# A change to a kernel

A Trainium2 kernel in raw Bass. Each change is traced through the code before it is run; then its result is given, and at the end why.

## The inputs

From the reference program:

~~~python
D_MODEL = 1024
BATCH = 1
SEQ = 256
DEPTH = 2
N_MIXERS = 2
N_A_LAYERS = (DEPTH + 1) // 2
N_B_LAYERS = DEPTH // 2
DA_HEADS = 8
DA_HEAD_DIM = 64
DA_V_DIM = 2 * DA_HEAD_DIM
Q_BLOCK = 128
REL_BUCKETS = 32
REL_MAX_EXACT = REL_BUCKETS // 2
REL_MAX_DIST = 128
SGU_CHUNK = 128
SGU_WIDTH = D_MODEL
SGU_GROUPS = 8
SGU_GROUP_DIM = SGU_WIDTH // SGU_GROUPS
D_FF = 2816
N_MOD = 9
EPS = 1e-6
NEG_INF = -1e30
NEG_INF_2 = -1e30
HG_HEADS = 8
HG_DK = 128
HG_DV = D_MODEL // HG_HEADS
HG_CHUNK = 64
NSA_HEADS = 16
NSA_KV = 4
NSA_GROUP = NSA_HEADS // NSA_KV
NSA_HD = D_MODEL // NSA_HEADS
CMP_LEN = 32
CMP_STRIDE = 16
SEL_LEN = 64
SEL_TOPK = 16
WINDOW = 512
Q_BLOCK_2 = 32
FORCED_SCORE = 1e4
CONV_W = 3
_drawn_inputs = setup_inputs
def setup_inputs(seed=0):
    out = dict(first_inputs(seed))
    for name, value in second_inputs(seed + 1).items():
        if name != "x":
            out[name + "_2"] = value
    return out
def setup_inputs(seed=0):
    import zlib
    import numpy as np
    out = dict(_drawn_inputs(seed))
    spreads = {}
    factors = {'attn_q_norm': 3.136,
     'attn_k_norm': 3.774,
     'attn_lq2': 7.289,
     'attn_lk2': 5.095,
     'sgu_ln_g': 3.271,
     'sgu_ln_b': 8.0,
     'norm_mix_2': 4.391,
     'norm_ffn_2': 6.942,
     'final_norm_2': 8.887,
     'hg_gnorm_2': 8.0,
     'nsa_cmp_pe_2': 35.663,
     'ffn_conv_b_2': 8.0}
    for name, (base, spread) in spreads.items():
        noise = np.random.default_rng([zlib.crc32(name.encode()), seed]).standard_normal(out[name].shape)
        drawn = base * np.exp(spread * noise) if base else spread * noise
        out[name] = __import__('jax').numpy.asarray(drawn.astype(out[name].dtype))
    for name, factor in factors.items():
        out[name] = (out[name] * factor).astype(out[name].dtype)
    return out
~~~

## The kernel

This version passes the check below. Parts that the changes do not touch are left out, as marked.

~~~python
import math
from contextlib import ExitStack
import numpy as np
import concourse.bass as bass
from concourse import mybir
F32 = mybir.dt.float32
F32R = mybir.dt.float32r
U32 = mybir.dt.uint32
I32 = mybir.dt.int32
ALU = mybir.AluOpType
ACT = mybir.ActivationFunctionType
AX = mybir.AxisListType.X
P = 128
SEQ = 256
NT = SEQ // P
D = 1024
KB = D // P
# ... lines 18 to 21 left out
RAW = 6
SPL = 3
WARM = 8
# ... lines 25 to 32 left out
NSA_HEADS = 16
NSA_KV = 4
NSA_HPG = NSA_HEADS // NSA_KV
NSA_HD = 64
CMP_LEN = 32
CMP_STRIDE = 16
NC = (SEQ - CMP_LEN) // CMP_STRIDE + 1
FAR = 1e32
FFN_SLABS = 3 * FI
PHASES = ["F0", "A", "F1", "F2", "G", "F3", "H", "C0", "N", "C1"]
SLABS_OF = {"A": 16, "G": 12, "H": 20, "N": 15}
BASE = {}
_n = 0
for _p in PHASES:
    BASE[_p] = _n
    _n += SLABS_OF.get(_p, FFN_SLABS)
FFNS = [p for p in PHASES if p[0] in "FC"]
V2 = 2 * N_MOD
MODS = {"F0": (0, 1, 2), "A": (3, 4, 5), "F1": (6, 7, 8), "F2": (9, 10, 11), "G": (12, 13, 14),
# ... lines 52 to 58 stand in the diff
        OPND[_p + "o"] = len(OPND)
# ... lines 60 to 67 left out
def build(nc, T, out):
    phases = PHASES
    nslabs = sum(SLABS_OF.get(p, FFN_SLABS) for p in phases)
    with ExitStack() as ctx:
        def sb(name, cols, dt=F32):
            return ctx.enter_context(nc.sbuf_tensor(name, [P, cols], dt))
        def sem(name):
            return ctx.enter_context(nc.semaphore(name))
# ... lines 76 to 79 left out
        ada_acc = sb("ada_acc", D)
# ... lines 81 to 98 left out
        def view(a, b):
            return work[:, a:b]
# ... lines 101 to 127 left out
        first_bias = small[:, 56:60]
        dacc = ctx.enter_context(nc.psum_tensor("dacc", [P, NT * D], F32))
        up = ctx.enter_context(nc.psum_tensor("up", [P, 2 * 512], F32))
        misc = ctx.enter_context(nc.psum_tensor("misc", [P, 2 * 512], F32))
        def bank(t, j):
            return t[:, j * 512:(j + 1) * 512]
# ... lines 134 to 154 left out
        S = {n: sem(n) for n in names}
        hi_done, lo_done, slab_used = S["hi_done"], S["lo_done"], S["slab_used"]
# ... lines 157 to 159 left out
            def link(ins):
                count[0] += 1
                ins.then_inc(s, 1)
                eng.wait_ge(s, count[0])
# ... lines 164 to 194 left out
            return T["ffn_w_up_2"][l][:, 0:DFF], T["ffn_w_up_2"][l][:, DFF:2 * DFF], T["ffn_w_down_2"][l]
# ... lines 196 to 202 stand in the diff
                n += KB
# ... lines 204 to 207 left out
        def x_before(norm):
            i = norm_list.index(norm)
            return x_count(phases[i - 1]) if i else KB
        def after(p):
            return BASE[p] + SLABS_OF.get(p, FFN_SLABS) + 1
        def normed_count(p):
            return KB * (phases.index(p) + 1)
# ... lines 215 to 221 stand in the diff
            o = (4 + int(p[1])) * P + 22 * w + 2 * i + j
# ... lines 223 to 226 left out
        gate_first, up_first = view(5120, 5632), view(5632, 6144)
        RW = SEQ + 2
# ... lines 229 to 235 left out
        qT = view(0, 2048)
# ... lines 237 to 258 left out
        ks_t, kw_t, kc_t, vc_t = (view(2048 + 512 * j, 2560 + 512 * j) for j in range(4))
        vs_sb, vw_sb = view(4096, 4608), view(4608, 5120)
        w1_sb = [view(5120 + 2048 * j, 7168 + 2048 * j) for j in range(2)]
        w2_sb = [view(9216 + 64 * j, 9280 + 64 * j) for j in range(2)]
        n_prob = [view(5120 + 768 * j, 5888 + 768 * j) for j in range(3)]
        n_pt = [view(7424 + 768 * j, 8192 + 768 * j) for j in range(2)]
        gates = view(9344, 9440)
        kc2 = view(9440, 9500)
        vc_sb = view(9504, 9760)
# ... lines 268 to 274 stand in the diff
        def col_slab(w, c0):
            v = w[:, c0:c0 + 256].rearrange("(k p) n -> p k n", p=P)
            return [(lambda t, a=a: t.rearrange("p (k n) -> p k n", k=KB)[:, 4 * a:4 * a + 4, :],
                     v[:, 4 * a:4 * a + 4, :]) for a in range(2)]
# ... lines 279 to 281 left out
        def mixer_slabs(p):
# ... lines 283 to 290 left out
            if p == "H":
                w = T["hg_w_in_2"][0]
                return ([col_slab(w, (1024 + 256 * m) % 2048) for m in range(8)]
                        + [row_slab(w[:, 2048:3072], m) for m in range(4)]
                        + [col_slab(w, 3072 + 256 * m) for m in range(4)]
# ... lines 296 to 302 stand in the diff
                    c0 = ((m // 2) * 2 * NSA_HPG + g * NSA_HPG + 2 * (m % 2)) * NSA_HD
# ... lines 304 to 310 stand in the diff
                for g in range(2):
                    r0 = ((m // 2) * 2 * NSA_HPG + g * NSA_HPG + 2 * (m % 2)) * NSA_HD
                    src.append((lambda t, g=g: t[g * 64:(g + 1) * 64, :].rearrange("p (b n) -> p b n", b=2),
                                wo[r0:r0 + P, :].rearrange("(b r) n -> r b n", b=2)))
# ... lines 315 to 321 stand in the diff
        PE_MIX, ACT_MIX, DVE_MIX = {}, {}, {}
        ab_banks = [bank(up, 0), bank(up, 1)] + [bank(dacc, j) for j in range(4)]
        sgu_banks = [bank(up, 0), bank(up, 1), bank(dacc, 0), bank(dacc, 1)]
        last_banks = [bank(up, 0), bank(up, 1), bank(dacc, 0), bank(dacc, 1)]
        nsa_banks = [bank(up, 0), bank(up, 1), bank(misc, 0), bank(misc, 1)] + [bank(dacc, j) for j in range(4)]
# ... lines 327 to 340 left out
        def act_head_squares(act, inst, first, src):
            for j in range(src.shape[1] // P):
# ... lines 343 to 345 left out
                o = 512 + (n % 4) * P
# ... lines 347 to 353 stand in the diff
                if m == 0:
                    pe.wait_ge(S["mod_done"], left_vector("A") + 1)
                if m >= 2:
                    pe.wait_ge(S["rs_done"], m - 1)
                pe.matmul(bank(misc, m % 2), pair_ones[:, :], sq_sb[m % 2], start=True, stop=True).then_inc(S["ss_done"], 1)
# ... lines 359 to 417 left out
        def act_attention(act, link, split_hi, split_hi_next, head_norm, gain_root_row):
# ... lines 419 to 441 left out
            def exps(h):
                act.wait_ge(S["maxed"], h + 1)
                for j, (o, n) in enumerate(((0, SEQ), (3 * P, SEQ), (SEQ, P), (3 * P + SEQ, P))):
                    s = prob[h % 3][:, o:o + n]
                    last = act.activation(s, s, ACT.Exp, bias=nmax[:, 4 * (h % 3) + j:4 * (h % 3) + j + 1],
                                          accum_out=sums[:, 4 * (h % 3) + j:4 * (h % 3) + j + 1])
                    last.then_inc(S["expd"], 1)
            def probs_back(h):
                act.wait_ge(S["turned_p"], h + 1)
                act.copy(attn[h % 3], bank(dacc, h % 2)[:, 0:3 * P]).then_inc(S["p_done"], 1)
            def result(h):
                act.wait_ge(S["pv_done"], h + 1)
                act_head_squares(act, 0, 2 * h, bank(dacc, 2 + h % 2)[:, 0:SEQ])
                act.copy(qT[:, h * SEQ:(h + 1) * SEQ], bank(dacc, 2 + h % 2)[:, 0:SEQ]).then_inc(S["o_done"], 1)
# ... lines 456 to 462 left out
            head_norm(0, head_gain)
# ... lines 464 to 470 stand in the diff
                a = lam_in[:, P * i:P * i + 64]
# ... lines 472 to 476 left out
            def scale_qk(m):
                dve.wait_ge(S["rs_done"], m + 1)
                link(dve.reciprocal(rs_sb[m % 2], rs_sb[m % 2]))
                dst = (qT, kT)[m // 4][:, (m % 4) * 512:(m % 4 + 1) * 512]
# ... lines 481 to 527 left out
            for m in range(1, 3):
                split_lo(b + 12 + m + 2)
# ... lines 530 to 536 stand in the diff
                row_product(b + m, operand_stat(m), m == 0, m == 3, normed_count("G") - KB + 2 * m + 2)
# ... lines 538 to 542 left out
            pe.wait_ge(S["mod_done"], left_vector("G") + 1)
# ... lines 544 to 563 left out
        def act_gating(act, link, split_hi, split_hi_next, head_norm, gain_root_row):
            b = BASE["G"]
            for m in range(9):
# ... lines 567 to 572 left out
                if m == 6:
                    act.wait_ge(S["ln_stats"], 1)
                    var = bn_out.rearrange("p (t s) -> p t s", s=2)[:, :, 1]
                    act.activation(var, var, ACT.Sqrt, bias=eps_col).then_inc(S["ln_sqrt"], 1)
                if m >= 5:
                    act.wait_ge(slab_used, b + m)
                    act.activation(qT[:, (m - 5) * 512:(m - 4) * 512], sgu_banks[m - 5],
                                   ACT.Gelu).then_inc(S["gelu_done"], 1)
            for c in range(4):
                act.wait_ge(S["gated"], c + 1)
                act.copy(operand_hi[:, c * 512:(c + 1) * 512], qT[:, c * 512:(c + 1) * 512]).then_inc(S["gated_hi"], 1)
# ... lines 584 to 590 stand in the diff
                for h in range(2):
                    link(dve.bn_stats(bn[:, 6 * h:6 * h + 6], vg_sb[:, t * D + 512 * h:t * D + 512 * (h + 1)]))
# ... lines 593 to 647 left out
        def hgrn_pool_levels(pool):
            for n in range(4 * len(LEVELS)):
                a, w, m, f = level_halves(n)
                o = slice(a * 512, (a + 1) * 512)
                for h, t in ((0, kT), (1, qT)):
                    pool.wait_ge(S["level_exp"], 2 * n + h + 1)
# ... lines 654 to 660 stand in the diff
                if m >= 6:
# ... lines 662 to 726 left out
        def act_hgrn(act, link, split_hi, split_hi_next, head_norm, gain_root_row):
# ... lines 728 to 764 left out
            for n in range(4 * len(LEVELS)):
# ... lines 766 to 769 left out
                src = f(b_sb[:, a * 512:(a + 1) * 512], 1) if m == P else f(t, 1)
# ... lines 771 to 779 left out
            head_norm(1, cols[:, 2 * P + 97:2 * P + 98])
# ... lines 781 to 787 stand in the diff
            link(dve.tensor_tensor(lb_tmp[:, 0:8], l0, lb_tmp[:, 16:24], ALU.subtract))
# ... lines 789 to 887 left out
        def nsa_head(n):
            bb, f = n // 2, n % 2
# ... lines 890 to 894 left out
# ... lines 895 to 901 stand in the diff
# ... lines 902 to 911 left out
            for n in range(NSA_HEADS):
                bb, f, _, _, slope = nsa_head(n)
                link(pool.tensor_scalar(cb[:, f, :, bb, :], cd, -slope, None, ALU.mult))
            link(pool.memset(late_row, 1.0))
# ... lines 916 to 962 stand in the diff
            def scores(n):
                bb, f, p, _, _ = nsa_head(n)
                r = slice(64 * f, 64 * f + 64)
                if n >= 2:
                    pe.wait_ge(S["nb_done"], n - 1)
# ... lines 968 to 974 stand in the diff
# ... lines 975 to 988 left out
            def values(n):
# ... lines 990 to 994 left out
                pe.matmul(o, vc_sb[0:NC, p * P:(p + 1) * P], c_pt[n % 2][0:NC, :], start=True, stop=False,
                          skip_group_check=True)
                for br, v in enumerate((vs_sb, vw_sb)):
                    pt = n_pt[n % 2][:, br * 3 * P:(br + 1) * 3 * P]
                    pe.matmul(o, v[:, p * P:(p + 1) * P], pt[:, 0:SEQ], start=False, stop=False, skip_group_check=True)
# ... lines 1000 to 1042 stand in the diff
                    s = n_prob[n % 3][:, o:o + w]
                    i = 4 * (n % 3) + j
                    act.activation(s, s, ACT.Exp, bias=n_nmax[:, i:i + 1],
                                   accum_out=n_sums[:, i:i + 1]).then_inc(S["nexp_done"], 1)
            def probs_back(n):
                act.wait_ge(S["npt_pe"], n + 1)
                if n >= 2:
                    act.wait_ge(S["npv_pe"], n - 1)
                act.copy(n_pt[n % 2], dacc[:, 0:768])
                act.copy(c_pt[n % 2][0:NC, :], dacc[0:NC, 768:1024]).then_inc(S["npt_done"], 1)
            def result(n):
                bb, f, _, _, _ = nsa_head(n)
                r = slice(64 * f, 64 * f + 64)
                act.wait_ge(S["npv_pe"], n + 1)
                act.copy(qT[r, bb * SEQ:(bb + 1) * SEQ],
                         bank(dacc, 2 + n % 2)[r, 0:SEQ]).then_inc(S["no_done"], 1)
                if n % 4 == 3:
# ... lines 1060 to 1078 stand in the diff
                w = windows[q].rearrange("p (l f b n) -> p l f b n", f=2, b=2, n=NC)
                o = 3 * P + a * CMP_LEN + q * CMP_STRIDE
                dve.wait_ge(S["nk_done"], a + 1)
                if a:
                    dve.wait_ge(S["hid_pe"], q + 1)
                for f in range(2):
                    r = slice(64 * f, 64 * f + 64)
                    for blk in range(2):
                        ins = dve.tensor_tensor(w[r, :, f, blk, :], src[r, blk, q:q + NC, :].rearrange("p n s -> p s n"),
# ... lines 1088 to 1118 stand in the diff
                    for t in range(NT):
                        c = c_sum[:, (f * NT + t) * KB:(f * NT + t + 1) * KB].rearrange("p (g h) -> p g h", g=2)
# ... lines 1121 to 1126 left out
            def bias_and_max(n):
# ... lines 1128 to 1134 left out
                early = pr[:, 512:768].rearrange("p (r k) -> p r k", r=2)
# ... lines 1136 to 1142 stand in the diff
                dve.tensor_reduce(m[:, 2:4], late, AX, ALU.max, negate=True).then_inc(S["nmax_done"], 1)
            def scale(n):
# ... lines 1145 to 1157 left out
            def operand_rest(c):
                o = slice(c * 512, (c + 1) * 512)
# ... lines 1160 to 1165 stand in the diff
                if n == 0:
# ... lines 1167 to 1177 stand in the diff
            return view(8192, 9216) if v == 1 else ada_acc
# ... lines 1179 to 1187 left out
        def ada_load(eng, v, k, it=0, source=None):
# ... lines 1189 to 1199 left out
        def _(sp):
# ... lines 1201 to 1252 left out
            for i, name in enumerate(("attn_lq1", "attn_lk1", "attn_lq2", "attn_lk2")):
                sp.dma_start(lam_in[:, 64 * i:64 * i + 64], T[name].to_broadcast([P, 64])).then_inc(S["lam_in"], 16)
            sp.dma_start(rel_tab[0:HEADS, :], T["rel_bias"].rearrange("b h -> h b"),
# ... lines 1256 to 1261 stand in the diff
                        sp.dma_start(dst, bass.AP(tensor=rel_dram.tensor, offset=rel_dram.offset + o,
                                                  ap=[[HEADS * REL_W - 1, P], [REL_W, HEADS], [1, n]])).then_inc(S["rel_in"], 16)
                if p == "G":
                    sp.dma_start(ws_raw.rearrange("p (g s) -> p g s", g=8),
                                 T["sgu_w_s"][0].rearrange("g t s -> t g s")).then_inc(S["ws_in"], 16)
                    sp.dma_start(bs_row[0:1, :], T["sgu_b_s"][0:1].rearrange("a g t -> a (g t)")).then_inc(S["bs_in"], 16)
                    for dst, src in ((ln_g_row, T["sgu_ln_g"]), (ln_b_row, T["sgu_ln_b"])):
                        sp.dma_start(dst, src.to_broadcast([P, D])).then_inc(S["bs_in"], 16)
                if p == "N":
                    for a in range(2):
                        for g in range(2):
                            sp.dma_start(w1_sb[a][64 * g:64 * g + 64, :].rearrange("p (l f) -> p l f", f=64),
                                         T["nsa_cmp_w1_2"][0][a].rearrange("(l d) f -> d l f", d=64)).then_inc(S["w1_in"], 16)
                        sp.dma_start(w2_sb[a][0:64, :], T["nsa_cmp_w2_2"][0][a]).then_inc(S["w1_in"], 16)
            for p in phases:
                if p in FFNS:
                    ffn(p)
# ... lines 1279 to 1285 stand in the diff
                sp.wait_ge(hi_done, nslabs + 1)
            for t in range(NT):
                sp.wait_ge(S["out_scaled"], 2 * t + 2)
                sp.dma_start(out[0, t * P:(t + 1) * P, :], out_rows[:, t * D:(t + 1) * D]).then_inc(S["stored"], 16)
            sp.wait_ge(S["stored"], 32)
        @block.gpsimd
        def _(pool):
# ... lines 1293 to 1329 left out
            for p in phases:
# ... lines 1331 to 1335 left out
                if p in FFNS:
                    if p in FIRST_VEC:
# ... lines 1338 to 1343 stand in the diff
                            for k in range(KB):
                                ada_load(pool, v + 1, k, it, w[u // n][k * P:(k + 1) * P, bass.ds(it * D + (u % n) * D, D)])
# ... lines 1346 to 1362 left out
        def _(pe):
            def slab_ready(s, it=0):
                pe.wait_ge(lo_done, s + 1 + RAW * it)
# ... lines 1366 to 1369 left out
            def col_product(s, dst, first_of=None):
                if first_of is not None:
                    first_product(s, dst, first_of)
                    return
                sl = (slab(hi, s, SPL), slab(lo, s, SPL))
                for k in range(KB):
                    for b in range(2):
                        last = three(dst[:, b * SEQ:(b + 1) * SEQ], [t[:, k * SEQ + b * P:k * SEQ + (b + 1) * P] for t in sl],
                                     [op_k(t, k) for t in (operand_hi, operand_lo)], k == 0 and b == 0, k == KB - 1)
                last.then_inc(slab_used, 1)
# ... lines 1380 to 1432 left out
            def token_product(s, dst, c0, w):
                for t in range(NT):
                    for k in range(KB):
                        last = three(dst[:, t * w:(t + 1) * w],
                                     [op_k(o, k)[:, t * P:(t + 1) * P] for o in (operand_hi, operand_lo)],
                                     [slab(o, s, SPL)[:, k * SEQ + c0:k * SEQ + c0 + w] for o in (hi, lo)],
                                     k == 0, k == KB - 1)
                last.then_inc(slab_used, 1)
# ... lines 1441 to 1459 left out
            def ada_sum(v, it=0):
                pe.wait_ge(S["ada_step"], KB * (v + 1) + KB * it)
                if v >= 1:
                    pe.wait_ge(S["mod_done"], v + it)
                for k in range(KB):
                    last = pe.matmul(bank(misc, 1)[:, k:k + 1], acc_of(v)[:, k * P:(k + 1) * P], ones[:, 0:1],
                                     start=True, stop=True, skip_group_check=True)
                last.then_inc(S["ada_summed"], 1)
            def keep_warm(o, n):
                for _ in range(n):
                    pe.matmul(o[:, 0:P], ones[:, :], ident[:, :], start=True, stop=True, skip_group_check=True)
# ... lines 1471 to 1500 left out
            def ffn(p):
# ... lines 1502 to 1523 left out
                if p in raw_first:
                    pe.wait_ge(S["up_scaled"], raw_first.index(p) + 1)
                down(0, start=True)
                ups(2)
                down(1)
# ... lines 1529 to 1539 stand in the diff
            pe.transpose(bank(misc, 0)[:, 0:2 * KB], c_rows[0:2 * KB, :], ident[0:2 * KB, 0:2 * KB]).then_inc(S["c_psum"], 1)
# ... lines 1541 to 1556 left out
            spread(misc[:, SEQ:2 * SEQ], rstd).then_inc(S["spread"], 1)
            ada_sum(1)
            for p in phases:
                if p != phases[0] and p not in raw_first:
                    norm(p)
                if p in FFNS:
# ... lines 1563 to 1569 stand in the diff
                    last = pe.transpose(last_banks[2 * t + k // 4][:, (k % 4) * P:(k % 4 + 1) * P],
# ... lines 1571 to 1574 left out
        def _(act):
            link = chain(act, S["act_chain"])
            def split_hi(s, it=0):
                if s >= nslabs:
                    return
                act.wait_ge(raw_full[s % RAW], 32 * (s // RAW + 1) + 32 * it)
                if s >= SPL:
                    act.wait_ge(slab_used, s - SPL + 1 + RAW * it)
                for take, put in split_views(s):
                    last = act.copy(put(slab(hi, s, SPL)), take(slab(raw, s, RAW)))
                last.then_inc(hi_done, 1)
# ... lines 1586 to 1633 left out
            def ffn(p):
                b = BASE[p]
                conv = p[0] == "C"
                def first_silu():
# ... lines 1638 to 1642 left out
                    for j in range(2):
# ... lines 1644 to 1649 left out
                        act.activation(gate_first[:, o], gate_first[:, o], ACT.Identity,
# ... lines 1651 to 1657 stand in the diff
                    u = count_up(p, i)
                    act.wait_ge(slab_used, s + 1 + RAW * it)
                    if u:
                        act.wait_ge(S["prod_done"], u + 2 * it)
                    if not conv:
                        act.activation(silu_sb, bank(up, 0), ACT.Silu).then_inc(S["silu_done"], 1)
# ... lines 1664 to 1676 left out
                def iteration(i, it=0, ahead=False):
                    a = b + 3 * i - 1
                    if not ahead:
                        split_hi(a + 2, it)
                    silu(a, i, it)
                    split_hi(a + 3, it)
                    conv_silu(i, it)
                    split_hi(a + 4, it)
                    hidden_hi(i, it)
# ... lines 1686 to 1725 left out
        def _(dve):
            link = chain(dve, S["dve_chain"])
            def split_lo(s, it=0):
                if s >= nslabs:
                    return
                dve.wait_ge(hi_done, s + 1 + RAW * it)
                for take, put in split_views(s):
                    last = dve.tensor_tensor(put(slab(lo, s, SPL)), take(slab(raw, s, RAW)),
                                             put(slab(hi, s, SPL)).bitcast(F32), ALU.subtract)
                last.then_inc(lo_done, 1)
# ... lines 1736 to 1768 left out
            def mod_vector(v, it=0):
                dve.wait_ge(S["ada_summed"], v + 1 + it)
                if isinstance(it, int):
                    o, b = modcol[:, v * KB:(v + 1) * KB], cols[:, v * KB:(v + 1) * KB]
                else:
                    o, b = modcol[:, bass.ds(it * KB + v * KB, KB)], cols[:, bass.ds(it * KB + v * KB, KB)]
                dve.tensor_tensor(o, bank(misc, 1)[:, 0:KB], b, ALU.add).then_inc(S["mod_done"], 1)
# ... lines 1776 to 1813 left out
            def first_scaled(p, m):
                row = rstd_row[:, :].unsqueeze(1).to_broadcast([P, 2, SEQ])
                dve.wait_ge(slab_used, BASE[p] + m + 1)
                dve.tensor_copy(first_bias[:, 2 * m:2 * m + 2], first_banks(m, SEQ, 1).rearrange("p b n -> p (b n)"))
                dve.tensor_tensor((gate_first, up_first)[m].rearrange("p (b n) -> p b n", b=2), first_banks(m, 0, SEQ), row,
                                  ALU.mult).then_inc(S[("gate_scaled", "up_scaled")[m]], 1)
# ... lines 1820 to 1827 left out
                dve.scalar_tensor_tensor(block, block, gain, gain_row[:, :], ALU.mult, ALU.mult).then_inc(S["x_done"], 1)
# ... lines 1829 to 1876 left out
            def ffn(p):
# ... lines 1878 to 1947 left out
                iteration(2, 0, v, 4, (2, 1, 1))
# ... lines 1949 to 1960 stand in the diff
                link(dve.reciprocal(head_ms, head_ms))
# ... lines 1962 to 2000 left out
            for p in phases:
                norm(p)
# ... lines 2003 to 2009 stand in the diff
# ... lines 2010 to 2023 left out
~~~

## The check

Each version is built for the chip and then run in the instruction-level simulator with its race detector on. The run must end, and the outputs must be finite and agree with the reference within bounds. A version can fail by a data race, a semaphore race, a deadlock, NaN or inf, wrong values, a read of memory that it has not written, or a refusal by the build. The simulator fills memory that was never written with NaN and refuses most reads of bytes that still belong to an earlier tile.

## Change 1, to the kernel above

~~~diff
--- before.py
+++ after.py
@@ -52,7 +52,7 @@
         "F3": (15, 16, 17), "H": (V2, V2 + 1, V2 + 2), "C0": (V2 + 3, V2 + 4, V2 + 5),
         "N": (V2 + 6, V2 + 7, V2 + 8), "C1": (V2 + 9, V2 + 10, V2 + 11)}
 NV = V2 + 2 * N_MOD_2
-FIRST_VEC = {"F0": 2, "A": 7, "F1": 8, "F2": 13, "F3": 18, "H": 23, "C0": 24, "N": 29}
+FIRST_VEC = {"F0": 2, "A": 7, "F1": 8, "F2": 13, "F3": 18, "H": 23, "C0": 24, "C1": 29}
 OPND = {}
 for _p in PHASES:
     if _p in SLABS_OF:
@@ -196,7 +196,8 @@
         OUT_COL = {"F1": 2 * P + 100, "F3": 2 * P + 108}
         norm_list = phases + ["last"]
         gained = [phases[i + 1] for i, p in enumerate(phases) if p in OUT_COL]
-        raw_first = [p for p in FFNS if p != phases[0]]
+        raw_first = [p for p in phases[1:] if p in FFNS or p == "N"]
+        five_vectors = [p for p in FFNS if p in FIRST_VEC and p != phases[-1]]
         def x_count(p):
             n = KB
             for q in phases:
@@ -215,7 +216,7 @@
         def left_vector(p):
             i = phases.index(p)
             q = phases[i - 1] if i else None
-            return FIRST_VEC[q] + 4 if q in FFNS and q in FIRST_VEC else None
+            return FIRST_VEC[q] + 4 if q in five_vectors else None
         def count_up(p, i):
             return FFNS.index(p) * FI + i
         def tap(p, w, i, j, it=0):
@@ -268,7 +269,7 @@
         hid = [view(9760 + 60 * j, 9820 + 60 * j) for j in range(2)]
         dist = view(9888, 10272)
         cbias = view(10272, 10752)
-        windows = [view(10752, 11712), ada_acc[:, 0:960]]
+        windows = [view(10752, 11712), view(4096, 5056)]
         c_prob = view(10752, 11232)
         c_pt = [view(11232 + 256 * j, 11488 + 256 * j) for j in range(2)]
         n_small = view(11712, 11988)
@@ -296,7 +297,7 @@
                         + [row_slab(T["hg_w_out_2"][0], m) for m in range(4)])
             w = T["nsa_w_in_2"][0]
             wo = T["nsa_w_out_2"][0]
-            res = [col_slab(w, D)]
+            res = [col_slab(w, D), col_slab(w, D + 256)]
             for m in range(4):
                 src = []
                 for g in range(2):
@@ -304,7 +305,7 @@
                     src.append((lambda t, g=g: t.rearrange("p (k n) -> p k n", k=KB)[:, :, g * P:(g + 1) * P],
                                 w[:, c0:c0 + P].rearrange("(k p) n -> p k n", p=P)))
                 res.append(src)
-            for c0 in (1280, 1536, 2048, 1792, 2304, 2608 - 256):
+            for c0 in (2608 - 256, 1536, 2048, 1792, 2304):
                 res.append(col_slab(w, c0))
             for m in range(4):
                 src = []
@@ -315,7 +316,7 @@
                 res.append(src)
             return res
         def split_views(s):
-            if not BASE["N"] < s <= BASE["N"] + 4:
+            if not BASE["N"] + 2 <= s < BASE["N"] + 6:
                 return [(lambda t: t, lambda t: t)]
             return [(lambda t, c=c: t.rearrange("p (k g n) -> p k g n", k=KB, g=2)[:, :, :, c * 64:(c + 1) * 64],
                      lambda t, c=c: t.rearrange("p (k c g n) -> p k c g n", k=KB, c=2, g=2)[:, :, c]) for c in range(2)]
@@ -347,7 +348,7 @@
                 act.activation(ada_acc[:, o:o + P], src[:, j * P:(j + 1) * P], ACT.Square,
                                accum_out=head_ms[:, first + j:first + j + 1]).then_inc(S["hn_sq"], 1)
         def pe_attention(pe, slab_ready, col_product, row_product, down_product, operand_stat, operand_mov, ada_sum, token_product,
-                    gain_sum):
+                    gain_sum, raw_products, keep_warm):
             b = BASE["A"]
             def square_sum(m):
                 pe.wait_ge(S["sq_done"], m + 1)
@@ -464,7 +465,8 @@
             for m in range(1, 3):
                 split_hi(b + 12 + m + 2)
             split_hi_next("A")
-        def dve_attention(dve, link, split_lo, ada_tile, mod_vector, residual, gain_reciprocal, gain_update, head_norm):
+        def dve_attention(dve, link, split_lo, ada_tile, mod_vector, residual, gain_reciprocal, gain_update, head_norm,
+                     first_scaled):
             b = BASE["A"]
             dve.wait_ge(S["lam_in"], 64)
             for i in range(2):
@@ -530,7 +532,7 @@
             residual("A")
         PE_MIX["A"], ACT_MIX["A"], DVE_MIX["A"] = pe_attention, act_attention, dve_attention
         def pe_gating(pe, slab_ready, col_product, row_product, down_product, operand_stat, operand_mov, ada_sum, token_product,
-                    gain_sum):
+                    gain_sum, raw_products, keep_warm):
             b = BASE["G"]
             for m in range(4):
                 slab_ready(b + m)
@@ -584,7 +586,8 @@
             for m in range(1, 3):
                 split_hi(b + 8 + m + 2)
             split_hi_next("G")
-        def dve_gating(dve, link, split_lo, ada_tile, mod_vector, residual, gain_reciprocal, gain_update, head_norm):
+        def dve_gating(dve, link, split_lo, ada_tile, mod_vector, residual, gain_reciprocal, gain_update, head_norm,
+                     first_scaled):
             b = BASE["G"]
             def statistics(t):
                 dve.wait_ge(S["gelu_done"], 1 + t)
@@ -654,7 +657,7 @@
                     pool.tensor_tensor(f(wlev[n % 4], h), f(wlev[n % 4], h), f(t[:, o], h),
                                        ALU.mult).then_inc(S["level_w"], 1)
         def pe_hgrn(pe, slab_ready, col_product, row_product, down_product, operand_stat, operand_mov, ada_sum, token_product,
-                    gain_sum):
+                    gain_sum, raw_products, keep_warm):
             b = BASE["H"]
             for m in range(8):
                 slab_ready(b + m)
@@ -781,7 +784,8 @@
             for m in range(3):
                 split_hi(b + 16 + m + 2)
             split_hi_next("H")
-        def dve_hgrn(dve, link, split_lo, ada_tile, mod_vector, residual, gain_reciprocal, gain_update, head_norm):
+        def dve_hgrn(dve, link, split_lo, ada_tile, mod_vector, residual, gain_reciprocal, gain_update, head_norm,
+                     first_scaled):
             b = BASE["H"]
             l0, l1 = cols[:, 2 * P + 80:2 * P + 88], cols[:, 2 * P + 88:2 * P + 96]
             link(dve.tensor_tensor(lb_tmp[:, 16:24], l0, l1, ALU.max))
@@ -895,7 +899,7 @@
         c_dist = n_small[:, 104:104 + NT * NC]
         c_prob4 = c_prob.rearrange("p (f t b n) -> p f t b n", f=2, t=NT, n=NC)
         def nsa_pool_tables(pool, link):
-            pool.wait_ge(S["x_done"], x_before("N"))
+            pool.wait_ge(slab_used, BASE["N"] + 2)
             for o, n, base in ((0, SEQ, P), (SEQ, P, 0)):
                 d = dist[:, o:o + n]
                 link(pool.iota(d, pattern=[[-1, n]], base=base, channel_multiplier=1,
@@ -916,47 +920,31 @@
             pool.affine_select(out=late_row, in_=late_row, compare_op=ALU.is_ge, fill=0.0, base=-(CMP_LEN - 1),
                                pattern=[[0, 1]], channel_multiplier=1).then_inc(S["dist_done"], 1)
         def pe_nsa(pe, slab_ready, col_product, row_product, down_product, operand_stat, operand_mov, ada_sum, token_product,
-                    gain_sum):
+                    gain_sum, raw_products, keep_warm):
             b = BASE["N"]
-            for m in range(11):
+            def column(m, dst):
                 slab_ready(b + m)
-                if m == 3:
-                    pe.wait_ge(S["mod_done"], left_vector("N") + 1)
-                if m < 8:
-                    col_product(b + m, nsa_banks[m - 1 if 1 <= m <= 4 else max(m, 4)], "N" if m == 0 else None)
-                else:
-                    pe.wait_ge(S["nq_done"], m - 7)
-                    token_product(b + m, nsa_banks[m - 8], *((0, SEQ) if m < 10 else (SEQ - 3 * NSA_HEADS, 3 * NSA_HEADS)))
-            pe.wait_ge(S["nq_done"], 4)
-            ada_sum(29)
-            pe.wait_ge(S["w1_in"], 96)
-            pe.wait_ge(S["nv_done"], 2)
-            for a in range(2):
+                col_product(b + m, dst, "N" if m == 2 else None)
+            def tokens(m, dst, c0, w):
+                slab_ready(b + m)
+                token_product(b + m, dst, c0, w)
+            def hidden(a):
                 for q in range(2):
                     pe.wait_ge(S["windows_done"], 2 * a + q + 1)
                     for l in range(CMP_STRIDE):
                         w = (q * CMP_STRIDE + l) * 64
-                        last = pe.matmul(bank(up, a)[0:64, 0:NSA_KV * NC], w1_sb[a][:, w:w + 64],
+                        last = pe.matmul(bank(dacc, 1 + a)[0:64, 0:NSA_KV * NC], w1_sb[a][:, w:w + 64],
                                          windows[q][:, l * NSA_KV * NC:(l + 1) * NSA_KV * NC],
                                          start=(q == 0 and l == 0), stop=(q == 1 and l == CMP_STRIDE - 1),
                                          skip_group_check=True)
                     last.then_inc(S["hid_pe"], 1)
-            pe.wait_ge(S["hid_act"], 1)
-            pe.wait_ge(S["nk_done"], 4)
-            pe.matmul(bank(dacc, 2)[0:64, 0:NSA_KV * NC], w2_sb[0][0:64, :], hid[0][0:64, :], start=True,
-                      stop=True).then_inc(S["kc_pe"], 1)
-            pe.wait_ge(S["hid_act"], 2)
-            for g in range(NSA_KV):
-                last = pe.matmul(bank(dacc, 3)[0:NC, g * 64:(g + 1) * 64], hid[1][0:64, g * NC:(g + 1) * NC],
-                                 w2_sb[1][0:64, :], start=True, stop=True, skip_group_check=True)
-            last.then_inc(S["kc_pe"], 1)
             def compressed_scores():
                 pe.wait_ge(S["kc_done"], 1)
                 for t in range(NT):
                     for bb in range(KB):
                         o = (t * KB + bb) * 2 * NC
                         p = bb // NSA_HPG
-                        last = pe.matmul(bank(dacc, 0)[:, o:o + 2 * NC], qT[:, bb * SEQ + t * P:bb * SEQ + (t + 1) * P],
+                        last = pe.matmul(bank(misc, 0)[:, o:o + 2 * NC], qT[:, bb * SEQ + t * P:bb * SEQ + (t + 1) * P],
                                          kc2[:, p * 2 * NC:(p + 1) * 2 * NC], start=True, stop=True,
                                          skip_group_check=True)
                 last.then_inc(S["cs_done"], 1)
@@ -968,7 +956,7 @@
                 q = qT[r, bb * SEQ:(bb + 1) * SEQ]
                 k = work[r, 2048:3072].rearrange("p (r b s) -> p r b s", r=2, b=2)[:, :, p, :]
                 pe.matmul(bank(up, n % 2), q[:, P:SEQ], k, start=True, stop=True, skip_group_check=True)
-                pe.matmul(bank(misc, n % 2)[:, 0:SEQ], q[:, 0:P], k[:, :, 0:P], start=True, stop=True,
+                pe.matmul(bank(misc, (n + 1) % 2)[:, 0:SEQ], q[:, 0:P], k[:, :, 0:P], start=True, stop=True,
                           skip_group_check=True).then_inc(S["nqk_pe"], 1)
             def turn_probs(n):
                 bb, f, _, _, _ = nsa_head(n)
@@ -1000,43 +988,98 @@
                     last = pe.matmul(o[:, P:SEQ], v[:, SEQ + p * P:SEQ + (p + 1) * P], pt[:, SEQ:3 * P], start=False,
                                      stop=(br == 1), skip_group_check=True)
                 last.then_inc(S["npv_pe"], 1)
+            raw_products("N")
+            column(2, bank(up, 0))
+            column(3, bank(up, 1))
+            column(4, bank(misc, 0))
+            pe.wait_ge(S["up_scaled"], raw_first.index("N") + 1)
+            pe.wait_ge(S["w1_in"], 96)
+            hidden(0)
+            pe.wait_ge(S["mod_done"], left_vector("N") + 1)
+            column(5, bank(misc, 1))
+            tokens(6, bank(dacc, 0), SEQ - 3 * NSA_HEADS, 3 * NSA_HEADS)
+            pe.wait_ge(S["hid_act"], 1)
+            pe.matmul(bank(dacc, 3)[0:64, 0:NSA_KV * NC], w2_sb[0][0:64, :], hid[0][0:64, :], start=True,
+                      stop=True).then_inc(S["kc_pe"], 1)
+            hidden(1)
+            pe.wait_ge(S["nq_done"], 1)
+            column(7, bank(up, 0))
+            pe.wait_ge(S["hid_act"], 2)
+            for g in range(NSA_KV):
+                last = pe.matmul(bank(dacc, 1)[0:NC, g * 64:(g + 1) * 64], hid[1][0:64, g * NC:(g + 1) * NC],
+                                 w2_sb[1][0:64, :], start=True, stop=True, skip_group_check=True)
+            last.then_inc(S["kc_pe"], 1)
+            pe.wait_ge(S["nq_done"], 4)
             compressed_scores()
+            column(8, bank(up, 1))
+            pe.wait_ge(S["nk_done"], 4)
+            scores(0)
+            tokens(9, bank(dacc, 3), 0, SEQ)
+            pe.wait_ge(S["cl_done"], 1)
+            scores(1)
+            tokens(10, bank(dacc, 2), 0, SEQ)
+            pe.wait_ge(S["ngate_done"], 1)
             pe.wait_ge(S["kc_done"], 2)
-            pe.wait_ge(S["ngate_done"], 1)
-            pe.wait_ge(S["mod_done"], 30)
-            for n in range(NSA_HEADS + 3):
+            for n in range(2, NSA_HEADS + 3):
                 if n < NSA_HEADS:
                     scores(n)
-                if 2 <= n < NSA_HEADS + 2:
+                if n < NSA_HEADS + 2:
                     turn_probs(n - 2)
+                else:
+                    pe.wait_ge(S["nb_done"], NSA_HEADS)
+                    keep_warm(bank(up, 0), WARM)
+                if n == 3:
+                    pe.wait_ge(S["nv_done"], 2)
                 if n >= 3:
                     values(n - 3)
             pe.wait_ge(S["no_done"], NSA_HEADS)
             pe_out("N", pe, slab_ready, down_product, operand_mov)
         def act_nsa(act, link, split_hi, split_hi_next, head_norm, gain_root_row):
             b = BASE["N"]
-            for m in range(12):
-                split_hi(b + m + 2)
-                if 2 <= m <= 5:
-                    act.activation(qT[:, (m - 2) * 512:(m - 1) * 512], nsa_banks[m - 2], ACT.Copy,
-                                   scale=float(NSA_HD) ** -0.5).then_inc(S["nq_done"], 1)
-                elif m == 1 or 6 <= m <= 8:
-                    act.copy((kc_t, vc_t, ks_t, kw_t)[max(m - 5, 0)], nsa_banks[max(m - 1, 4)]).then_inc(S["nk_done"], 1)
-                elif 9 <= m <= 10:
-                    act.copy((vs_sb, vw_sb)[m - 9], nsa_banks[m - 9]).then_inc(S["nv_done"], 1)
-            act.activation(gates, bank(misc, 0)[:, 0:NT * 3 * NSA_HEADS], ACT.Sigmoid).then_inc(S["ngate_done"], 1)
-            for a in range(2):
+            r = raw_first.index("N")
+            def hidden(a):
                 act.wait_ge(S["hid_pe"], 2 * a + 2)
                 act.activation(hid[a][0:64, :].rearrange("p (b f n) -> p f b n", f=2, n=NC),
-                               bank(up, a)[0:64, 0:NSA_KV * NC].rearrange("p (f b n) -> p f b n", f=2, n=NC),
+                               bank(dacc, 1 + a)[0:64, 0:NSA_KV * NC].rearrange("p (f b n) -> p f b n", f=2, n=NC),
                                ACT.Silu).then_inc(S["hid_act"], 1)
+            def queries(m):
+                act.wait_ge(slab_used, b + m + 3)
+                act.activation(qT[:, m * 512:(m + 1) * 512], (bank(up, 0), bank(up, 1), bank(misc, 0), bank(misc, 1))[m],
+                               ACT.Copy, scale=float(NSA_HD) ** -0.5).then_inc(S["nq_done"], 1)
+            split_hi(b + 4)
+            for a, (dst, src, done) in enumerate(((kc_t, gate_first, "gate_scaled"), (vc_t, up_first, "up_scaled"))):
+                act.wait_ge(S[done], r + 1)
+                for j in range(2):
+                    last = act.activation(dst[:, j * SEQ:(j + 1) * SEQ], src[:, j * SEQ:(j + 1) * SEQ], ACT.Identity,
+                                          bias=first_bias[:, 2 * a + j:2 * a + j + 1])
+                last.then_inc(S["nk_done"], 1)
+            split_hi(b + 5)
+            queries(0)
+            split_hi(b + 6)
+            queries(1)
+            split_hi(b + 7)
+            queries(2)
+            hidden(0)
+            split_hi(b + 8)
+            queries(3)
             act.wait_ge(S["kc_pe"], 1)
             for f in range(2):
                 last = act.copy(kc2[64 * f:64 * f + 64, :].rearrange("p (b f n) -> p f b n", f=2, n=NC)[:, f],
-                                bank(dacc, 2)[0:64, 0:NSA_KV * NC].rearrange("p (b f n) -> p f b n", f=2, n=NC)[:, f])
+                                bank(dacc, 3)[0:64, 0:NSA_KV * NC].rearrange("p (b f n) -> p f b n", f=2, n=NC)[:, f])
             last.then_inc(S["kc_done"], 1)
+            split_hi(b + 9)
+            hidden(1)
+            act.activation(gates, bank(dacc, 0)[:, 0:NT * 3 * NSA_HEADS], ACT.Sigmoid).then_inc(S["ngate_done"], 1)
+            act.wait_ge(slab_used, b + 8)
+            act.copy(ks_t, bank(up, 0)).then_inc(S["nk_done"], 1)
+            split_hi(b + 10)
             act.wait_ge(S["kc_pe"], 2)
-            act.copy(vc_sb[0:NC, :], bank(dacc, 3)[0:NC, 0:SEQ]).then_inc(S["kc_done"], 1)
+            act.copy(vc_sb[0:NC, :], bank(dacc, 1)[0:NC, 0:SEQ]).then_inc(S["kc_done"], 1)
+            act.wait_ge(S["cl_done"], 1)
+            act.activation(c_prob, c_prob, ACT.Exp).then_inc(S["cexp_done"], 1)
+            act.wait_ge(slab_used, b + 9)
+            act.copy(kw_t, bank(up, 1)).then_inc(S["nk_done"], 1)
+            split_hi(b + 11)
             def exps(n):
                 act.wait_ge(S["nmax_done"], n + 1)
                 for j, (o, w) in enumerate(((512, P), (512 + P, P), (0, SEQ), (SEQ, SEQ))):
@@ -1060,19 +1103,25 @@
                     o = slice(n // 4 * 512, (n // 4 + 1) * 512)
                     act.wait_ge(S["no_done"], n + 1)
                     act.copy(operand_hi[:, o], qT[:, o]).then_inc(S["no_hi"], 1)
-            act.wait_ge(S["cl_done"], 1)
-            act.activation(c_prob, c_prob, ACT.Exp).then_inc(S["cexp_done"], 1)
-            for n in range(NSA_HEADS + 3):
+            exps(0)
+            act.wait_ge(slab_used, b + 10)
+            act.copy(vs_sb, bank(dacc, 3)).then_inc(S["nv_done"], 1)
+            split_hi(b + 12)
+            exps(1)
+            act.wait_ge(slab_used, b + 11)
+            act.copy(vw_sb, bank(dacc, 2)).then_inc(S["nv_done"], 1)
+            split_hi(b + 13)
+            for n in range(2, NSA_HEADS + 3):
+                if n < NSA_HEADS + 2:
+                    probs_back(n - 2)
                 if n < NSA_HEADS:
                     exps(n)
-                if 2 <= n < NSA_HEADS + 2:
-                    probs_back(n - 2)
                 if n >= 3:
                     result(n - 3)
-            for m in range(1, 3):
-                split_hi(b + 11 + m + 2)
+            split_hi(b + 14)
             split_hi_next("N")
-        def dve_nsa(dve, link, split_lo, ada_tile, mod_vector, residual, gain_reciprocal, gain_update, head_norm):
+        def dve_nsa(dve, link, split_lo, ada_tile, mod_vector, residual, gain_reciprocal, gain_update, head_norm,
+                     first_scaled):
             b = BASE["N"]
             def make_windows(a, q):
                 src = (kc_t, vc_t)[a].rearrange("p (b c s) -> p b c s", b=2, s=CMP_STRIDE)
@@ -1088,31 +1137,33 @@
                                                 cols[r, o:o + CMP_STRIDE].unsqueeze(2).to_broadcast([64, CMP_STRIDE, NC]),
                                                 ALU.add)
                 ins.then_inc(S["windows_done"], 1)
-            for m in range(11):
-                split_lo(b + m + 2)
-                if m < KB:
-                    ada_tile(29, m)
-                if m == KB:
-                    link(dve.memset(windows[0], 0.0))
-                    link(dve.memset(kc2, 0.0))
-                    make_windows(0, 0)
-            mod_vector(29)
-            link(dve.memset(windows[1], 0.0))
+            split_lo(b + 3)
+            first_scaled("N", 0)
+            first_scaled("N", 1)
+            split_lo(b + 4)
+            for t in (windows[0], windows[1], kc2):
+                link(dve.memset(t, 0.0))
+            make_windows(0, 0)
             make_windows(0, 1)
+            split_lo(b + 5)
+            split_lo(b + 6)
             make_windows(1, 0)
             make_windows(1, 1)
-            split_lo(b + 13)
+            split_lo(b + 7)
+            split_lo(b + 8)
+            split_lo(b + 9)
             dve.wait_ge(S["dist_done"], 1)
             dve.wait_ge(S["cs_done"], 1)
             rows = c_prob.rearrange("p (r n) -> p r n", n=NC)
             link(dve.tensor_tensor(c_prob.rearrange("p (f r n) -> p f r n", f=2, n=NC),
-                                   dacc[:, 0:2 * NT * KB * NC].rearrange("p (r f n) -> p f r n", f=2, n=NC),
+                                   misc[:, 0:2 * NT * KB * NC].rearrange("p (r f n) -> p f r n", f=2, n=NC),
                                    cbias.rearrange("p (f r n) -> p f r n", f=2, n=NC), ALU.add))
             link(dve.tensor_reduce(c_max, rows, AX, ALU.max))
             dve.tensor_tensor(rows, rows, c_max.unsqueeze(2).to_broadcast([P, 32, NC]),
                               ALU.subtract).then_inc(S["cl_done"], 1)
             def compressed_probs():
                 dve.wait_ge(S["cexp_done"], 1)
+                dve.wait_ge(S["ngate_done"], 1)
                 link(dve.tensor_reduce(c_sum, rows, AX, ALU.add))
                 link(dve.reciprocal(c_sum, c_sum))
                 for f in range(2):
@@ -1136,7 +1187,7 @@
                 link(dve.scalar_tensor_tensor(late, dist[:, 0:SEQ].unsqueeze(1).to_broadcast([P, 2, SEQ]), -slope,
                                               bank(up, n % 2).rearrange("p (r k) -> p r k", r=2), ALU.mult, ALU.add))
                 dve.scalar_tensor_tensor(early, dist[:, SEQ:3 * P].unsqueeze(1).to_broadcast([P, 2, P]), -slope,
-                                         bank(misc, n % 2)[:, 0:SEQ].rearrange("p (r k) -> p r k", r=2), ALU.mult,
+                                         bank(misc, (n + 1) % 2)[:, 0:SEQ].rearrange("p (r k) -> p r k", r=2), ALU.mult,
                                          ALU.add).then_inc(S["nb_done"], 1)
                 dve.wait_ge(S["nb_done"], n + 1)
                 link(dve.tensor_reduce(m[:, 0:2], early, AX, ALU.max, negate=True))
@@ -1160,6 +1211,7 @@
                 dve.wait_ge(S["no_hi"], c + 1)
                 dve.tensor_tensor(operand_lo[:, o], qT[:, o], operand_hi[:, o].bitcast(F32),
                                   ALU.subtract).then_inc(S["operand_ready"], 1)
+            split_lo(b + 10)
             for n in range(NSA_HEADS + 1):
                 if n < NSA_HEADS:
                     bias_and_max(n)
@@ -1167,11 +1219,12 @@
                     compressed_probs()
                 if n:
                     scale(n - 1)
+                if n in (0, 1, 3):
+                    split_lo(b + (11, 12, 0, 13)[n])
                 if n >= 8 and n % 4 == 0:
                     operand_rest(n // 4 - 2)
             operand_rest(3)
-            for m in range(1, 3):
-                split_lo(b + 11 + m + 2)
+            split_lo(b + 14)
             residual("N")
         PE_MIX["N"], ACT_MIX["N"], DVE_MIX["N"] = pe_nsa, act_nsa, dve_nsa
         def acc_of(v):
@@ -1256,6 +1309,8 @@
                          allow_slow_non_contiguous=True).then_inc(S["rel_rows"], 16)
             def mixer_parameters(p):
                 sp.wait_ge(S["norm_lo"], normed_count(p))
+                if p == "N":
+                    sp.wait_ge(S["nk_done"], 2)
                 if p == "A":
                     sp.wait_ge(S["rel_out"], 32)
                     for o, n, dst in ((P - 1, SEQ, rel_bias[:, :, 0:SEQ]), (2 * P - 1, P, rel_bias[:, :, SEQ:3 * P])):
@@ -1279,7 +1334,7 @@
                     continue
                 for m, src in enumerate(mixer_slabs(p)):
                     load(BASE[p] + m, 0, src)
-                    if m == RAW - 1:
+                    if m == (RAW if p == "N" else RAW - 1):
                         mixer_parameters(p)
             if phases[-1] in FFNS:
                 load(nslabs, 0, down_src(phases[-1], FI - 1))
@@ -1338,6 +1393,8 @@
                         v = FIRST_VEC[p]
                         for k in range(ATILES, KB):
                             ada_load(pool, v, k)
+                        if p not in five_vectors:
+                            continue
                         w = T["ada_w"] if v + 1 < V2 else T["ada_w_2"]
                         u, n = (v + 1, N_MOD) if v + 1 < V2 else (v + 1 - V2, N_MOD_2)
                         with pool.Fori(0, (FI - 3) // 2) as it:
@@ -1529,11 +1586,11 @@
                 with pe.Fori(0, (FI - 3) // 2) as it:
                     for i in (3, 4):
                         ups(i, it)
-                        if v is not None and i == 3:
+                        if p in five_vectors and i == 3:
                             ada_sum(v, it)
                         down(i - 1, it)
                 if v is not None:
-                    ada_sum(v + 4)
+                    ada_sum(v + 4 if p in five_vectors else v)
                 down(FI - 1, stop=True)
             pe.wait_ge(S["c_in"], 32)
             pe.wait_ge(S["const_done"], 1)
@@ -1563,7 +1620,7 @@
                     ffn(p)
                 else:
                     PE_MIX[p](pe, slab_ready, col_product, row_product, down_product, operand_stat, operand_mov, ada_sum,
-                              token_product, gain_sum)
+                              token_product, gain_sum, raw_products, keep_warm)
             norm_sums("last", wide=False)
             for t in range(NT):
                 for k in range(KB):
@@ -1651,7 +1708,7 @@
                                        bias=first_bias[:, j:j + 1]).then_inc(S["gate_full"], 1)
                     for j in range(2 if conv else 0):
                         o = slice(j * SEQ, (j + 1) * SEQ)
-                        act.wait_ge(S["gate_full"], 2 * (n - raw_first.index("C0")) + 2)
+                        act.wait_ge(S["gate_full"], 2 * int(p[1]) + 2)
                         act.activation(silu_sb[:, o], gate_first[:, o], ACT.Identity, scale=tap(p, 2, 0, j),
                                        bias=tap(p, 3, 0, j)).then_inc(S["tap_a"], 1)
                 def silu(s, i, it=0):
@@ -1949,12 +2006,15 @@
                 if p in gained:
                     gain_reciprocal(p)
                 with dve.Fori(0, (FI - 3) // 2) as it:
-                    iteration(3, it, None if v is None else v + 1, 0, (0, 0, 3), summed=v)
+                    more = p in five_vectors
+                    iteration(3, it, v + 1 if more else None, 0, (0, 0, 3), summed=v if more else None)
                     if p in gained:
                         gain_update(p, 0, it)
-                    iteration(4, it, None if v is None else v + 1, 3, (2, 2, 1))
+                    iteration(4, it, v + 1 if more else None, 3, (2, 2, 1))
                     if p in gained:
                         gain_update(p, 1, it)
+                if v is not None and not more:
+                    mod_vector(v)
                 residual(p)
             def head_norm(inst, src, gain, gate=None):
                 dve.wait_ge(S["hn_root"], inst + 1)
@@ -2003,7 +2063,8 @@
                 if p in FFNS:
                     ffn(p)
                 else:
-                    DVE_MIX[p](dve, link, split_lo, ada_tile, mod_vector, residual, gain_reciprocal, gain_update, head_norm)
+                    DVE_MIX[p](dve, link, split_lo, ada_tile, mod_vector, residual, gain_reciprocal, gain_update, head_norm,
+                               first_scaled)
             norm("last")
 def kernel(**inputs):
     import numpy as _np
~~~

### Trace

1. Hunks in order.
- FIRST_VEC: vector 29 moves from N to C1.
- raw_first gains N; five_vectors is new; left_vector uses it.
- windows[1] moves from ada_acc to view(4096, 5056).
- Slab list of N: k and v columns become slabs 0 and 1, queries 2 to 5, gates 6, ks 7, kw 8, values 9 and 10, output 11 to 14; split_views follows.
- Mixer signatures gain raw_products, keep_warm and first_scaled.
- nsa_pool_tables waits on slab_used.
- pe_nsa, act_nsa and dve_nsa are reordered: banks of up, misc and dacc, semaphores nk_done, nq_done, hid_pe, kc_pe, cs_done, nv_done, and the split calls.
- SP waits for nk_done 2 before w1, and calls mixer_parameters after m == 6.
- Pool, PE and DVE FFN code for C1's single vector; the gate_full index.

2. raw_first. It is now F1, F2, F3, C0, N, C1. The old index difference would give C1 the value 2; `2 * int(p[1]) + 2` gives 2 for C0 and 4 for C1. With two gate_full increments per conv phase, this closes.

3. Slab list. The old count was 1+4+6+4 = 15. The new one is 2+4+5+4 = 15. SLABS_OF["N"] is 15, so C1 starts at b+15. Queries are slabs b+2 to b+5, and `BASE["N"] + 2 <= s < BASE["N"] + 6` matches.

4. windows[1] at 4096..5056 lies under vs_sb (4096..4608) and vw_sb (4608..5120). Can ACT write vs_sb while PE still reads windows? act_nsa's hidden(1) waits `hid_pe` >= 4 before the vs_sb copy. Closed.

5. w1_sb[0] at 5120..7168 covers gate_first and up_first. The DMA waits `S["nk_done"], 2`, which follows both ACT reads of these buffers. n_prob (5120..7424) is first written after scores(0), which PE issues after hidden(1); matmuls complete in program order by the Trainium skill's TensorE page. Closed.

6. PSUM. column(4) uses misc 0 and column(5) misc 1 after mod_done 29 (left_vector 28 plus 1). compressed_scores writes 480 columns of misc 0 after nq_done 4. scores(0) takes up 0 and misc 1, after nk_done 4 and nq_done 4; scores(1) takes misc 0 after cl_done, when DVE has read it. hidden uses dacc 1 and 2 after up_scaled. The kc matmul uses dacc 3; tokens(9) rewrites dacc 3 after nk_done 4, which ACT raises after its kc2 copy. The vc matmul writes dacc 1 after hid_act 2. tokens(10) writes dacc 2 after hidden(1) was read. turn_probs overwrites dacc 0 and 1 only after ngate_done and kc_done 2. These close.

7. Progress through the first half. split_hi(s) waits slab_used >= s-2. split_hi(b+8) needs b+6, which column(5) gives; split_hi(b+9) needs b+7, given by tokens(6); split_hi(b+10) needs b+8, given by column(7). PE's nk_done 4 needs cl_done, which needs cs_done, issued before. No cycle here.

8. Split totals, ACT. Old: `for m in range(12)` with `split_hi(b + m + 2)` gives b+2 to b+13, then `split_hi(b + 11 + m + 2)` for m = 1, 2 gives b+14 and b+15. New: b+4, 5, 6, 7, 8, 9, 10, 11, 12, 13, then `split_hi(b + 14)`. Slabs b+2 and b+3 at entry must come from the left-out raw path shared with the FFNs. At the exit, b+15 is no longer split.

9. Split totals, DVE. Old: b+2 to b+12, b+13, b+14, b+15. New: b+3 to b+10, then at n = 0, 1, 3 the tuple gives 11, 12, 13, then `split_lo(b + 14)`. Slab b+15 is missing here too.

10. Does split_hi_next("N") supply b+15? It is called in both versions and its definition does not change; its lines are left out. In the old kernel it ran after b+15 had been split. hi_done counts slabs, since split_lo(s) waits `s + 1` and slab_ready(s) waits `s + 1`, so splitting one slab twice would upset the passing counts. The other mixers agree: A (16 slabs) ends with b+16, G (12) with b+12, H (20) with b+20. An FFN's iteration(10) has a = b+29 and ends at b+33, again the next base. Everything therefore hands over with the next first slab already split, and N's call should start beyond it. N stays the predecessor of C1, and C1 was in raw_first before, so no changed list makes the call do more.

11. Consequence. After N's split_hi(b+14), hi_done is b+15. The next split is of slab b+16 and takes hi_done to b+16, where b+17 was meant. DVE's split of b+16 waits for b+17, so it needs one further split; PE's slab_ready for each C1 slab likewise lags by one. The slot of b+15 keeps older data. ACT may split one slab further because split_hi(s) needs only slab_used s-2, so the stall may come at once, through ACT waiting on DVE's scaling, or later. At the latest, SP's `sp.wait_ge(hi_done, nslabs + 1)` stands one increment short for ever, and PE's last slab_ready lacks its lo_done.

12. C1's vector 29. PE's ada_sum(29) waits ada_step 240 and mod_done 29. DVE does mod_vector(29) directly before residual("C1"), which reads modcol; a wait on mod_done 30 inside residual is not printed. The Trainium skill's VectorE page says a same-engine read after write needs a semaphore, so this stays a possible race, later than step 11.

13. Weighing. The missing split of b+15 on both engines is a count deficit that holds on every schedule, provided split_hi_next behaves as in the passing kernel. The residual race hangs on left-out lines. The forecast is a hang in C1.

Verdict before the run: it deadlocks (chance of passing: 23 in 100).

### Result

The version deadlocked.

~~~text
DeadlockException: Deadlock detected!
simulate(): machine quiescent with 30 timeline(s) still parked — deadlock:
  core 0 I-10177: parked on SemWait { wait: SyncWait { sync_type: semaphore, id: 123, ant_name: Some("lo_done"), wait_mode: sem_ge_imm, wait_value: Some(229), wait_reg: None }, receive_overhead_ns: 12 }
  core 0 I-12805: parked on SemWait { wait: SyncWait { sync_type: semaphore, id: 160, ant_name: Some("x_done"), wait_mode: sem_ge_imm, wait_value: Some(91), wait_reg: None }, receive_overhead_ns: 8 }
  core 0 I-15780: parked on SemWait { wait: SyncWait { sync_type: semaphore, id: 122, ant_name: Some("hi_done"), wait_mode: sem_ge_imm, wait_value: Some(230), wait_reg: None }, receive_overhead_ns: 7 }
[cut]
~~~

## Trying a fix

Steps 8 to 11 found it. C1 starts at slab 228; splits through `b + 14` leave both counts at 228. PE's `slab_ready(228)` waits for `lo_done` 229, and DVE's split of slab 229 for `hi_done` 230. The parked `x_done` 91 likely follows the stalled DVE. Both engines must split `b + 15`.

~~~diff
--- before.py
+++ after.py
@@ -1120,4 +1120,5 @@
                     result(n - 3)
             split_hi(b + 14)
+            split_hi(b + 15)
             split_hi_next("N")
         def dve_nsa(dve, link, split_lo, ada_tile, mod_vector, residual, gain_reciprocal, gain_update, head_norm,
@@ -1226,4 +1227,5 @@
             operand_rest(3)
             split_lo(b + 14)
+            split_lo(b + 15)
             residual("N")
         PE_MIX["N"], ACT_MIX["N"], DVE_MIX["N"] = pe_nsa, act_nsa, dve_nsa
~~~

The two calls bring `hi_done` and `lo_done` to 229 with slab 228 in its slot, as in the passing kernel. `split_hi(b + 15)` needs `slab_used` of `b + 13`, which the first two output slabs supply without any C1 work, so no cycle arises. The remaining risk is what the hang hid: C1's late vector 29, read by `residual("C1")` right after `mod_vector(v)`, and its other new counts. The first repair is firm; C1 itself is less certain. Chance of passing: 77 in 100.

The patched version passed the check.

The run confirms that one more split per engine closes the deadlock, and that the new counts of C1 and the late vector 29 pass the check; the patched version was not run on a chip. The patch cures the fault and gives up no part of the change. Restoring the old tail `for m in range(1, 3)`, which splits `b + 14` and `b + 15`, in place of the single call for `b + 14` would be the same mend. That `x_done` 91 follows from the stalled DVE remains a guess at left-out lines.

## Why change 1 failed

The wait of `split_lo` on `hi_done` and that of `slab_ready` on `lo_done` are for the slab number plus one (plus `RAW * it` in a loop), so a phase must split exactly as many slabs as the next one counts on. Before the change, the tail loops over `b + 11 + m + 2` reached the first slab of C1 on both engines, and the left-out code that follows them does not split that slab again. A chip would hang too, since no instruction makes the missing increments; not run.

The trace in hindsight. The forecast was right. Steps 8 to 11 decided it. Step 10 rested on the left-out body of `split_hi_next`, inferred from A, G, H and the FFNs; the message and the repair bear that inference out. Step 11 left open when the stall comes: the printed waits place it at C1's first slabs, before SP's final wait. The possible race of step 12 was not touched by the repair, and the patched version passed the race detector; the lines of `residual` are left out, and nothing about a chip follows.

To carry over. When a loop that splits or prefetches slabs for a counting semaphore is unrolled or reordered, list every slab index before and after on each engine, including the first slab of the next phase.
